# A change to a kernel

A Trainium2 kernel in raw Bass. Each change is traced through the code before it is run; then its result is given, and at the end why.

## The inputs

From the reference program:

~~~python
D_MODEL = 1024
BATCH = 1
SEQ = 256
DEPTH = 2
HEAD_DIM = 64
MLA_HEADS = 6
MLA_NOPE = 64
MLA_ROPE = 32
MLA_V = 64
MLA_QK = MLA_NOPE + MLA_ROPE
Q_LORA = 256
KV_LORA = 128
SWA_HEADS = 6
SWA_KV_HEADS = 2
SWA_GROUP = SWA_HEADS // SWA_KV_HEADS
WINDOW = 128
SB_HEADS = 4
BLOCK = 128
NUM_BUCKETS = 32
MAX_DISTANCE = 128
D_FF = 2816
ROPE_THETA = 10000.0
EPS = 1e-6
MLA_WIDTH = MLA_HEADS * MLA_V
SWA_WIDTH = SWA_HEADS * HEAD_DIM
SB_WIDTH = SB_HEADS * HEAD_DIM
D_MIX = MLA_WIDTH + SWA_WIDTH + SB_WIDTH
IN_SIZES = (Q_LORA, KV_LORA, MLA_ROPE,
            SWA_HEADS * HEAD_DIM, SWA_KV_HEADS * HEAD_DIM, SWA_KV_HEADS * HEAD_DIM,
            3 * SB_HEADS * HEAD_DIM)
D_IN = Q_LORA + KV_LORA + MLA_ROPE + (SWA_HEADS + 2 * SWA_KV_HEADS) * HEAD_DIM + 3 * SB_HEADS * HEAD_DIM
RET_HEADS = D_MODEL // 128
RET_QK_DIM = 64
RET_V_DIM = 128
RET_QK = RET_HEADS * RET_QK_DIM
RET_V = RET_HEADS * RET_V_DIM
CHUNK = 128
ROPE_BASE = 10000.0
POOL_WINDOWS = (2, 4, 8, 16)
def setup_inputs(seed=0):
    out = dict(first_inputs(seed))
    for name, value in second_inputs(seed + 1).items():
        if name != "x":
            out[name + "_2"] = value
    return out
def setup_inputs(seed=0):
    import zlib
    import numpy as np
    out = dict(_drawn_inputs(seed))
    spreads = {}
    factors = {'q_a_norm': 4.73,
     'mla_q_norm': 5.117,
     'mla_k_norm': 5.285,
     'swa_q_norm': 4.613,
     'swa_k_norm': 5.065,
     'sinks': 8.0,
     'b_ada_2': 4.198,
     'norm1_2': 8.0,
     'pool_scale_2': 3.045,
     'norm2_2': 7.736,
     'final_norm_2': 2.843}
    for name, (base, spread) in spreads.items():
        noise = np.random.default_rng([zlib.crc32(name.encode()), seed]).standard_normal(out[name].shape)
        drawn = base * np.exp(spread * noise) if base else spread * noise
        out[name] = __import__('jax').numpy.asarray(drawn.astype(out[name].dtype))
    for name, factor in factors.items():
        out[name] = (out[name] * factor).astype(out[name].dtype)
    return out
~~~

## The kernel

This version passes the check below. Parts that the changes do not touch are left out, as marked.

~~~python
from contextlib import ExitStack
import math
import numpy as np
import concourse.bass as bass
from concourse import mybir
F32 = mybir.dt.float32
F32R = mybir.dt.float32r
I32 = mybir.dt.int32
BF16 = mybir.dt.bfloat16
ALU = mybir.AluOpType
ACT = mybir.ActivationFunctionType
AX = mybir.AxisListType.X
P = 128
SEQ = 256
NT = SEQ // P
D = 1024
# ... lines 17 to 20 left out
MH, MQK, MNOPE, MROPE, MV = 6, 96, 64, 32, 64
QL, KVL = 256, 128
WH, WKV, HD = 6, 2, 64
# ... lines 24 to 30 left out
NBUCKET, MAXDIST = 32, 128
# ... lines 32 to 35 left out
SLOT = 1024
RING = 6
STRIPS = DFF // 256
UNITS_FFN = 4 * STRIPS + 2 * STRIPS
UNITS_MID1 = 16 + 2 + 2 + 8
UNITS_MID2 = 44 + 8 + 2 + 4 + 8
MOD_RING = 4
MOD_FIRST = [0, 9, 18, 24]
# ... lines 44 to 53 stand in the diff
def mod_slot(f, b):
    units = [m for m in range(8 * MOD_CHUNKS[f][0], 8 * MOD_CHUNKS[f][1]) if not on_pe(m)]
    to = [min(len(units), max(4 * e, len(units) * e // 10)) for e in (b - 1, b)]
    return units[to[0]:to[1]]
def mod_full(f, b):
    return [m // 8 for m in mod_slot(f, b) if m % 8 == 7 or on_pe(m + 1)]
def mod_source(chunk):
# ... lines 61 to 74 stand in the diff
A_S = 3072
A_X = 4608
A_MOD = A_X + 2048
A_BIAS = A_MOD + 4096
A_PROJ = A_X
A_QK = A_PROJ + NT * D_IN
# ... lines 81 to 97 left out
def constants():
    c = np.zeros((P, C_END), np.float32)
    i = np.arange(P)
    row, col = i[:, None], i[None, :]
# ... lines 102 to 122 left out
    ang = (np.arange(SEQ, dtype=np.float32)[:, None] * f[None, :]).astype(np.float64).reshape(NT, P, half)
    c[:, C_ROPE2:C_ROPE2 + 64] = np.cos(ang).transpose(1, 0, 2).reshape(P, 64)
    c[:, C_ROPE2 + 64:C_ROPE2 + 128] = np.sin(ang).transpose(1, 0, 2).reshape(P, 64)
    c2 = np.zeros((P, C2_END), np.float32)
# ... lines 127 to 131 left out
    for n, w in enumerate(POOLW):
# ... lines 133 to 135 left out
        c2[:, C2_POOL + 384 * n + 256:C2_POOL + 384 * (n + 1)] = m[P:, P:]
    return c, c2
V_C1, V_C2 = 240, 248
# ... lines 139 to 145 stand in the diff
X_PARTS = 4
X_GROUPS = ((0, 0, 2), (0, 2, 2), (0, 4, 4), (1, 0, 2), (1, 2, 2), (1, 4, 4))
X_BY_ACT = (2, 3, 4)
X_GROUP_OF = ((0, 1, 2, 2), (3, 4, 5, 5))
WARM = (4, 3)
TRB_LATENT = (0, 1)
TRB_MERGED = (4, 6, 5, 7)
PAIR_GROUPS = ((5, 2), (7, 2), (0, 2), (2, 2), (4, 1))
STRIP_BANKS = [2 * (s % 3) for s in range(7)] + [4, 6, 0, 2]
PREFETCH = 4
def need(eng, sem, value):
    if not isinstance(value, int) or value > 0:
        eng.wait_ge(sem, value)
def build(nc, A, out):
    with ExitStack() as ctx:
# ... lines 161 to 163 left out
        def S(name):
            if name not in sems:
                sems[name] = ctx.enter_context(nc.semaphore(name))
            return sems[name]
# ... lines 168 to 175 left out
        con = sb("con", [P, C_END])
        bias = sb("window_bias", [P, WH, 384])
        modacc = sb("mod_acc", [P, 2, D])
        modc = sb("mod_cols", [P, 8 * N_MOD])
        vec = sb("vectors", [P, 3 * P])
        silc = sb("silu_cond", [P, 16])
        gq96 = sb("gain_mla", [P, 2, MQK])
        gw64 = sb("gain_window", [P, 2, HD])
        sink = sb("sinks_row", [P, WH])
        rope1 = sb("rope_first", [P, 2, NT, 16])
        stat = sb("stat", [P, 96])
# ... lines 187 to 189 left out
        table_col = sb("table_col", [P, 1])
# ... lines 191 to 200 left out
        bank = [ctx.enter_context(nc.psum_tensor(f"bank{i}", [P, 512], F32)) for i in range(8)]
# ... lines 202 to 205 left out
        ident = con[:, C_ID:C_ID + P]
# ... lines 207 to 209 left out
        def ar(off, n):
            return arena[:, off:off + n]
# ... lines 212 to 216 left out
        modw = ar(A_MOD, MOD_RING * D).rearrange("p (r n) -> p r n", r=MOD_RING)
        xn = ar(A_X, 2048).rearrange("p (t n) -> p t n", t=NT)
        pos_i = ar(A_BIAS, 2).bitcast(I32)
        pos_q = ar(A_BIAS + 2, SEQ).bitcast(I32)
        pos_k = ar(A_BIAS + 258, 64).bitcast(I32).rearrange("p (t n) -> p t n", t=NT)
        relb, relb1 = ar(A_BIAS + 322, WH), ar(A_BIAS + 328, WH)
        posf_i, posf_q = ar(A_BIAS + 334, 2), ar(A_BIAS + 336, SEQ)
        posf_k = ar(A_BIAS + 592, 64).rearrange("p (t n) -> p t n", t=NT)
# ... lines 225 to 231 stand in the diff
        kv = ar(A_KV, NT * MH * 128).rearrange("p (t h n) -> p t h n", t=NT, h=MH)
        mlaT = ar(A_T, 12 * SEQ).rearrange("p (h n) -> p h n", h=12)
# ... lines 234 to 244 left out
        con2 = ar(A_C2, C2_END)
# ... lines 246 to 248 left out
        phases = []
# ... lines 250 to 272 left out
        def sum_bank(chunk):
            return 2 + chunk if chunk < MOD_CHUNKS[0][0] else MB
        def x_group(g, i):
            t, c0, w = X_GROUPS[g]
            return hf[:, i % 2, 0:P * w].rearrange("p (k n) -> p k n", k=w), (slice(c0, c0 + w), slice(P * t, P * (t + 1)))
        def x_is_scaled(eng, k, g):
            by = [i for i in range(len(X_GROUPS)) if (i in X_BY_ACT) == (g in X_BY_ACT)]
            eng.wait_ge(S("scaled_by_act" if g in X_BY_ACT else "scaled_by_dve"), len(by) * (k - 1) + by.index(g) + 1)
        def parts_at(tiles, c, w):
            return tiles[c // 2][:, c % 2:c % 2 + w, :].rearrange("p k n -> p (k n)")
# ... lines 283 to 325 stand in the diff
                    slot = n % RING
                    sp.wait_ge(S("lo_done"), n - RING + 2)
                    for half in range(2):
                        src = w.rearrange("(k p) (s n) -> p k s n", p=P, s=2)[:, 4 * h:4 * h + 4, half, col:col + 256]
                        dst = raw[:, slot:slot + 2, :].rearrange("p u (k s n) -> p (u k) s n", k=2, s=2)[:, :, half, :]
                        sp.dma_start(dst, src).then_inc(S(f"w_loaded{slot // 2}"), 16)
            def rows_pair(n, w, k0):
                slot = n % RING
                sp.wait_ge(S("lo_done"), n - RING + 2)
                for u in range(2):
                    src = w[k0 + u * P:k0 + (u + 1) * P, :]
                    sp.dma_start(raw[:, slot + u, :], src).then_inc(S(f"w_loaded{slot // 2}"), 16)
            def strip_pairs(n0, w, k_chunks, col, width):
                wv = w.rearrange("(k p) n -> p k n", p=P)
                for u in range(k_chunks // 2):
# ... lines 341 to 343 left out
                    dst = raw[:, nn % RING, 0:2 * width].rearrange("p (k n) -> p k n", k=2)
                    sp.dma_start(dst, wv[:, 2 * u:2 * u + 2, col:col + width]).then_inc(S(f"w_loaded{nn % RING // 2}"), 16)
            for kind, n0, a in phases:
# ... lines 347 to 373 left out
                else:
# ... lines 375 to 377 left out
                    for k in range(0, KD, 2):
                        if k == 4:
                            nn = n0 + 48
                            sp.wait_ge(S("lo_done"), nn - RING + 2)
                            for u in range(2):
                                dst = raw[:, (nn + u) % RING, 0:256].rearrange("p (g n) -> p g n", g=2)
# ... lines 384 to 389 left out
                        rows_pair(nn, A["w_pool_o_2"][l], P * k)
# ... lines 391 to 397 stand in the diff
                sp.dma_start(out[0, t * P:(t + 1) * P, :], xn[:, t, :]).then_inc(S("out_stored"), 16)
# ... lines 399 to 430 stand in the diff
        @block.scalar
        def _(act):
            seq = [0]
            def then(ins):
                seq[0] += 1
                ins.then_inc(S("act_step"), 1)
                act.wait_ge(S("act_step"), seq[0])
            def hi(slot, width, loaded, free):
                act.wait_ge(S(f"w_loaded{slot // 2}"), loaded)
                act.wait_ge(S("mm_done"), free)
# ... lines 441 to 453 stand in the diff
                    ins.then_inc(S("ss_ready"), 1)
            def root(k, t):
                act.wait_ge(S("ms_ready"), 2 * (k - 1) + t + 1)
                nc.scalar.activation(stat[:, 4 + t:5 + t], stat[:, 4 + t:5 + t], ACT.Sqrt).then_inc(S("rms_ready"), 1)
                act.wait_ge(S("rstd_ready"), 2 * (k - 1) + t + 1)
            def scale_x(t, h, sem):
                c = slice(512 * h, 512 * (h + 1))
                nc.scalar.activation(xn[:, t, c], x[:, t, c], ACT.Copy, scale=stat[:, 6 + t:7 + t]).then_inc(S(sem), 1)
            def x_scaled(a, banks, g):
                t, c0, w = X_GROUPS[g]
                act.wait_ge(S("tr_ready"), turned[0] + 2 * t + c0 // 4 + 1)
                need(act, S("hlo_done"), tr[0] - 1)
                for i in range(w):
                    c = c0 + i
                    ins = nc.scalar.activation(hf[:, tr[0] % 2, P * i:P * (i + 1)], bank[banks[2 * t + c // 4]][:, P * (c % 4):P * (c % 4 + 1)],
                                               ACT.Identity, scale=sclA[:, c:c + 1], bias=modc[:, 8 * a["mod"] + c:8 * a["mod"] + c + 1])
                ins.then_inc(S("scaled_by_act"), 1)
            def x_hi(g):
                src, at = x_group(g, tr[0])
                x_is_scaled(act, o_n[0], g)
                nc.scalar.activation(hhi[:, at[0], at[1]], src, ACT.Copy).then_inc(S("hhi_done"), 1)
                tr[0] += 1
# ... lines 476 to 489 left out
            def split_block0(after):
                kind, _, a = after
                act.wait_ge(S("scale_ready"), o_n[0])
                x_hi(0)
                x_hi(1)
                x_scaled(a, TRX_FFN if kind == "ffn" else TRX_MID, 2)
                x_hi(2)
            def split_block1(after):
                kind, _, a = after
                for g in (3, 4):
                    x_scaled(a, TRX_FFN if kind == "ffn" else TRX_MID, g)
                    x_hi(g)
                x_hi(5)
                turned[0] += 4
# ... lines 504 to 522 left out
            def prefetch(n, first=0):
# ... lines 524 to 541 stand in the diff
                    def silu(j, end):
                        act.wait_ge(S("mm_done"), end)
                        need(act, S("act_ready"), STRIPS * f + j)
                        for t in range(NT):
                            nc.scalar.activation(sg_t[:, t, :], bank[gu_banks(j)[t]][:, 0:256], ACT.Silu).then_inc(S("silu_done"), 1)
                    def act_hi(j, used):
                        act.wait_ge(S("actT_ready"), STRIPS * f + j + 1)
                        act.wait_ge(S("mm_done"), used)
# ... lines 550 to 777 left out
        def _(dve):
            V = nc.vector
            seq = [0]
            def then(ins):
                seq[0] += 1
                ins.then_inc(S("dve_step"), 1)
                dve.wait_ge(S("dve_step"), seq[0])
            def lo(slot, width, ready):
                dve.wait_ge(S("hi_done"), ready)
                V.tensor_tensor(wlo[:, slot, 0:width], raw[:, slot, 0:width], whi[:, slot, 0:width].bitcast(F32),
# ... lines 788 to 801 stand in the diff
                    need(dve, S("mod_summed"), chunk - 1)
                    V.tensor_scalar(acc, w, sc, None, ALU.mult).then_inc(S("mod_used"), 1)
                else:
                    dve.wait_ge(S("mod_used"), taken(m))
                    V.scalar_tensor_tensor(acc, w, sc, acc, ALU.mult, ALU.add).then_inc(S("mod_used"), 1)
            def mod_units(units):
                for m in units:
                    mod_unit(m)
            def mod_store(chunk):
                dve.wait_ge(S("mod_summed"), chunk + 1)
                at = slice(8 * chunk, 8 * (chunk + 1))
                eye = con[:, C_EYE:C_EYE + 32].unsqueeze(1).broadcast_to([P, 8, 32])
                V.tensor_tensor(modm[:, :, :], bank[sum_bank(chunk)][:, 0:256].rearrange("p (k j) -> p k j", k=8), eye, ALU.mult).then_inc(S("mod_masked"), 1)
                dve.wait_ge(S("mod_masked"), chunk + 1)
# ... lines 816 to 842 stand in the diff
                tmp = ar(A_T, 4 * heads * half).rearrange("p (q h n) -> p q h n", q=4, h=heads)
# ... lines 844 to 871 left out
            def x_scaled(a, banks, g):
                t, c0, w = X_GROUPS[g]
                dve.wait_ge(S("tr_ready"), turned[0] + 2 * t + c0 // 4 + 1)
                need(dve, S("hlo_done"), tr[0] + g - 1)
                for i in range(w):
                    c = c0 + i
                    ins = V.tensor_scalar(hf[:, (tr[0] + g) % 2, P * i:P * (i + 1)], bank[banks[2 * t + c // 4]][:, P * (c % 4):P * (c % 4 + 1)],
                                          sclA[:, c:c + 1], modc[:, 8 * a["mod"] + c:8 * a["mod"] + c + 1], ALU.mult, ALU.add)
                ins.then_inc(S("scaled_by_dve"), 1)
            def x_low(g):
                src, at = x_group(g, tr[0] + g)
                x_is_scaled(dve, scales[0], g)
                dve.wait_ge(S("hhi_done"), tr[0] + g + 1)
                V.tensor_tensor(hlo[:, at[0], at[1]], src, hhi[:, at[0], at[1]].bitcast(F32), ALU.subtract).then_inc(S("hlo_done"), 1)
# ... lines 886 to 930 left out
                V.tensor_tensor(x[:, t, c], x[:, t, c], xn[:, t, c], ALU.add).then_inc(S("x_done"), 1)
# ... lines 932 to 964 left out
            def scale_cols(a):
                dve.wait_ge(S("mod_stored"), a["mod"] + 2)
                sc = modc[:, 8 * (a["mod"] + 1):8 * (a["mod"] + 2)]
# ... lines 968 to 1015 stand in the diff
            for kind, n0, a in phases:
# ... lines 1017 to 1027 stand in the diff
                end = n0 + {"ffn": UNITS_FFN, "mid1": UNITS_MID1, "mid2": UNITS_MID2}[kind]
                after = phases[phase[0]] if phase[0] < len(phases) else None
                if kind == "ffn":
# ... lines 1031 to 1060 left out
                    boundary(phase[0], end, after, 2 if kind == "ffn" else 0)
                elif kind == "mid1":
                    m = mid1_n[0]
# ... lines 1064 to 1074 stand in the diff
                            V.tensor_copy(proj[:, 1, 512 * (s - 1):512 * s], bank[2 * (s - 1) + 1][:, :]).then_inc(S("strip_copied1"), 1)
                        if s == 1:
                            V.tensor_copy(latg[:, 0:2], vec[:, V_QA + 2 * l:V_QA + 2 * l + 2])
                            V.tensor_copy(latg[:, 2:3], vec[:, V_KVA + l:V_KVA + l + 1])
                        if s == 2:
                            dve.wait_ge(S("lat_sq"), m + 1)
                            V.tensor_scalar(stat[:, 8:10], stat[:, 8:10], 1.0 / QL, EPS, ALU.mult, ALU.add)
                            V.tensor_scalar(stat[:, 10:12], stat[:, 10:12], 1.0 / KVL, EPS, ALU.mult, ALU.add).then_inc(S("lat_ms"), 1)
# ... lines 1083 to 1159 left out
                    for h in range(12):
                        k = 12 * m + h
                        r = h % 2
                        dve.wait_ge(S("scores_ready"), k + 1)
# ... lines 1164 to 1171 stand in the diff
                        V.tensor_reduce(mx[:, 0:1], sc_t[:, r, 0:P], AX, ALU.max)
                        then(V.tensor_reduce(mx[:, 1:2], sc_t[:, r, P:384], AX, ALU.max))
                        if h < MH:
                            V.tensor_scalar(mx, mx, -1.0, None, ALU.mult).then_inc(S("max_ready"), 1)
                        else:
                            V.tensor_scalar(mx, mx, sink[:, h - MH:h - MH + 1], -1.0, ALU.max, ALU.mult).then_inc(S("max_ready"), 1)
# ... lines 1178 to 1327 left out
        def _(pe):
# ... lines 1329 to 1342 left out
            def keep_warm(count):
                for _ in range(count):
                    T.matmul(bank[5][:, :], zero_hi[:, 0:P], zero_hi[:, :], start=True, stop=True)
# ... lines 1346 to 1353 left out
            def last_rows(n, c, hi_, lo_):
                for t in range(NT):
                    for h in range(2):
                        for u in range(2):
                            if t == 0 and h == 0:
                                pe.wait_ge(S("lo_done"), n + u + 1)
                            wh = whi[:, (n + u) % RING, 512 * h:512 * (h + 1)]
                            wl = wlo[:, (n + u) % RING, 512 * h:512 * (h + 1)]
                            ins = products(bank[2 * t + h][:, :], c + u, t, wh, wl, False, u == 1, hi_, lo_)
# ... lines 1363 to 1380 stand in the diff
                    parts = src.rearrange("p (k r j) -> p r k j", r=4, j=32)
# ... lines 1382 to 1395 stand in the diff
                for c in range(0, chunks, 2):
# ... lines 1397 to 1411 left out
            def x_turn(t, banks):
                for h in range(2):
                    if t == 0:
                        pe.wait_ge(S("xn0_ready"), 2 * (ph[0] - 1) + h + 1)
                    else:
                        pe.wait_ge(S("xn1b_ready" if h else "xn1a_ready"), ph[0])
                    for i in range(4):
                        k = 4 * h + i
                        ins = T.transpose(bank[banks[2 * t + h]][:, P * i:P * (i + 1)], xn[:, t, P * k:P * (k + 1)], ident)
                    ins.then_inc(S("tr_ready"), 1)
            def first_strip(n, banks, trx):
                for t in range(NT):
                    for u in range(4):
# ... lines 1425 to 1433 left out
                        if t == 1:
                            ins.then_inc(S("mm_done"), 1)
                tr[0] += len(X_GROUPS)
            for kind, n0, a in phases:
                ph[0] += 1
# ... lines 1439 to 1449 stand in the diff
                    keep_warm(WARM[1])
                    first_strip(n0, strip_banks, trx)
# ... lines 1452 to 1486 left out
                    last_rows(c + 6, 0, ahi[:, 0], alo[:, 0])
# ... lines 1488 to 1504 stand in the diff
                        if u == 2:
# ... lines 1506 to 1508 left out
                    pe.wait_ge(S("hlo_done"), tr[0])
# ... lines 1510 to 1720 left out
INPUTS = ["x", "c", "positions", "rel_bias", "norm_g", "w_mod", "b_mod", "w_ffn1_gu", "w_ffn1_down", "w_in", "q_a_norm",
# ... lines 1722 to 1734 stand in the diff
    out = nc.dram_tensor("out_0", (1, SEQ, D), F32, kind="ExternalOutput").ap()
# ... lines 1736 to 1738 left out
~~~

## The check

Each version is built for the chip and then run in the instruction-level simulator with its race detector on. The run must end, and the outputs must be finite and agree with the reference within bounds. A version can fail by a data race, a semaphore race, a deadlock, NaN or inf, wrong values, a read of memory that it has not written, or a refusal by the build. The simulator fills memory that was never written with NaN and refuses most reads of bytes that still belong to an earlier tile.

## Change 1, to the kernel above

~~~diff
--- before.py
+++ after.py
@@ -44,10 +44,13 @@
 N_MOD = 30
 N_GATES = 10
 MOD_CHUNKS = [(2, 8), (8, 13), (13, 18), (18, 23), (23, 29), (29, 30)]
+MOD_FIRST_UNITS = 8 * MOD_CHUNKS[0][0]
 GATE_TURN = 4
 GATE_LOAD = 22
 def on_pe(m):
-    c0, c1 = next(c for c in [(0, 2)] + MOD_CHUNKS if 8 * c[0] <= m < 8 * c[1])
+    if m < MOD_FIRST_UNITS:
+        return True
+    c0, c1 = next(c for c in MOD_CHUNKS if 8 * c[0] <= m < 8 * c[1])
     return m % 8 == 7 and c1 - c0 > 5
 def taken(m):
     return sum(not on_pe(i) for i in range(m))
@@ -61,14 +64,14 @@
     if chunk < 18:
         return "w_mod", chunk // 9, D * (chunk % 9)
     return "w_ada_2", (chunk - 18) // 6, D * ((chunk - 18) % 6)
-C_ID, C_TRI, C_ONES = 0, 128, 256
-C_MASKC, C_MASKW, C_MASKS = 384, 768, 1152
-C_MASKA = 1536
-C_FREQ = 1920
-C_ROPE2 = C_FREQ + 16
-C_THR = C_ROPE2 + 4 * 32
-C_EYE = C_THR + 1
-C_END = C_EYE + 32
+C_ID, C_EYE, C_FREQ, C_THR, C_MASKW = 0, 128, 160, 176, 192
+C_FIRST = C_MASKW + 384
+C_TRI, C_ONES = C_FIRST, C_FIRST + 128
+C_MASKC = C_ONES + 128
+C_MASKS = C_MASKC + 384
+C_MASKA = C_MASKS + 384
+C_ROPE2 = C_MASKA + 384
+C_END = C_ROPE2 + 4 * 32
 C2_DECAY, C2_POOL = 0, RH * 256
 C2_END = C2_POOL + 4 * 384
 A_T = 0
@@ -139,7 +142,9 @@
 V_NORMG = 256
 V_N1, V_N2, V_ON = V_NORMG + 48, V_NORMG + 64, V_NORMG + 80
 V_QA, V_KVA, V_PS = V_NORMG + 96, V_NORMG + 100, V_NORMG + 102
-V_ROWS2 = V_PS + 8 - 256
+BIAS_AFTER = (3, 5, 8, 10, 12, 14)
+X_TURN_AFTER = 9
+TRX_FIRST = (0, 1, 6, 7)
 TRB = (6, 7, 4, 5)
 TRX_FFN = (6, 7, 0, 1)
 TRX_MID = (6, 7, 4, 5)
@@ -225,7 +230,8 @@
         bstep, ang = ar(A_BIAS + 656, WH), ar(A_BIAS + 662, 32).rearrange("p (t n) -> p t n", t=NT)
         bparts = ar(A_BIAS + 760, 10).bitcast(BF16)[:, 0:3 * WH].rearrange("p (q h) -> p q h", q=3)
         turns = ar(A_BIAS + 694, 64).rearrange("p (a t n) -> p a t n", a=2, t=NT)
-        reached = ar(A_T, 1024).bitcast(BF16).rearrange("p (k q) -> p k q", k=16)
+        turned_back = ar(A_BIAS + 770, 64).rearrange("p (a t n) -> p a t n", a=2, t=NT)
+        reached = [ar(A_T + 1024 * i, 1024).bitcast(BF16).rearrange("p (k q) -> p k q", k=16) for i in range(2)]
         proj = ar(A_PROJ, NT * D_IN).rearrange("p (t n) -> p t n", t=NT)
         qk1 = ar(A_QK, NT * 12 * MQK).rearrange("p (t h n) -> p t h n", t=NT, h=12)
         mix = ar(A_QK, 2048).rearrange("p (t n) -> p t n", t=NT)
@@ -283,43 +289,26 @@
         def hT_tiles(tile, dst0):
             return [tile[:, dst0 + c:dst0 + c + 2, :] for c in range(0, KD - dst0, 2)]
         latent_hi, latent_lo = [ahi[:, 0], kvhi], [alo[:, 0], kvlo]
-        rows = ar(A_X, 3 * P).rearrange("p (t n) -> p t n", t=3)
-        def load_rows(eng, first, end):
-            vectors = [
-                (0, 0, A["b_mod"][0].rearrange("(r n) -> r n", n=P), 72),
-                (0, 72, A["b_mod"][1].rearrange("(r n) -> r n", n=P)[0:56], 56),
-                (1, 0, A["b_mod"][1].rearrange("(r n) -> r n", n=P)[56:72], 16),
-                (1, 16, A["b_ada_2"].rearrange("l (r n) -> (l r) n", n=P), 96),
-                (1, V_C1 - P, A["c"].rearrange("a (r n) -> (a r) n", n=P), 8),
-                (1, V_C2 - P, A["c_2"].rearrange("a (r n) -> (a r) n", n=P), 8),
-                (2, 0, A["norm_g"].rearrange("l i (r n) -> (l i r) n", n=P), 48),
-                (2, V_N1 - 256, A["norm1_2"].rearrange("l (r n) -> (l r) n", n=P), 16),
-                (2, V_N2 - 256, A["norm2_2"].rearrange("l (r n) -> (l r) n", n=P), 16),
-                (2, V_ON - 256, A["out_norm"].rearrange("l (r n) -> (l r) n", n=P), 16),
-                (2, V_QA - 256, A["q_a_norm"].rearrange("l (r n) -> (l r) n", n=P), 4),
-                (2, V_KVA - 256, A["kv_a_norm"].rearrange("l (r n) -> (l r) n", n=P), 2),
-                (2, V_PS - 256, A["pool_scale_2"].rearrange("l (r n) -> (l r) n", n=P), 8),
-            ]
-            for tile, at, src, r in vectors[first:end]:
-                eng.dma_start(rows[at:at + r, tile, :], src).then_inc(S("rows_loaded"), 16)
+        def mod_load(eng, m):
+            name, layer, col = mod_source(m // 8)
+            k, was = m % 8, m - MOD_RING
+            if 0 <= was < MOD_FIRST_UNITS and was % 8 < 7:
+                eng.wait_ge(S("mod_read"), was - was // 8 + 1)
+            elif was >= 0 and on_pe(was):
+                eng.wait_ge(S("mod_summed"), was // 8 + 1)
+            else:
+                need(eng, S("mod_used"), taken(was + 1))
+            eng.dma_start(modw[:, m % MOD_RING, :], A[name][layer][k * P:(k + 1) * P, col:col + D]).then_inc(S(mod_sem(m)), 16)
+        def mod_sem(m):
+            return f"first_mod_loaded{m % MOD_RING}" if m < MOD_FIRST_UNITS else f"mod_loaded{m % MOD_RING}"
+        def mod_wait(eng, m):
+            loads = m // MOD_RING + 1
+            eng.wait_ge(S(mod_sem(m)), 16 * (loads if m < MOD_FIRST_UNITS else loads - MOD_FIRST_UNITS // MOD_RING))
         block = ctx.enter_context(nc.Block())
         @block.sync
         def _(sp):
-            load_rows(sp, 0, 6)
-            sp.dma_start(con[:, :], A["con"]).then_inc(S("const_loaded"), 16)
-            sp.dma_start(x[:, :, :], A["x"][0].rearrange("(t p) n -> p t n", p=P)).then_inc(S("x_loaded"), 16)
-            sp.dma_start(pos_i, A["positions"][0].rearrange("(t p) -> p t", p=P), allow_slow_non_contiguous=True).then_inc(S("pos_loaded"), 16)
-            sp.dma_start(pos_q, A["positions"][0].partition_broadcast(P)).then_inc(S("pos_loaded"), 16)
-            sp.wait_ge(S("zero_ready"), 2)
-            for g in range(4):
-                r = slice(NBUCKET * g, NBUCKET * (g + 1))
-                sp.dma_start(pos_k[r], A["positions"][0].rearrange("(t g n) -> g t n", t=NT, g=4)[g].partition_broadcast(NBUCKET)).then_inc(S("pos_loaded"), 16)
-                sp.dma_start(relb[r], A["rel_bias"]).then_inc(S("pos_loaded"), 16)
-                sp.dma_start(relb1[NBUCKET * g + 1:NBUCKET * (g + 1)], A["rel_bias"][0:NBUCKET - 1]).then_inc(S("pos_loaded"), 16)
-            for dst, src in ((gq96[:, 0, :], "mla_q_norm"), (gq96[:, 1, :], "mla_k_norm"),
-                             (gw64[:, 0, :], "swa_q_norm"), (gw64[:, 1, :], "swa_k_norm"), (sink[:, :], "sinks")):
-                sp.dma_start(dst, A[src][0].partition_broadcast(P)).then_inc(S("gains_loaded"), 16)
-            sp.wait_ge(S("mod_used"), 12)
+            for m in range(MOD_FIRST_UNITS):
+                mod_load(sp, m)
             def gu_strip(n0, w, col):
                 for h in range(2):
                     n = n0 + 2 * h
@@ -391,7 +380,7 @@
                     for k in range(0, KD, 2):
                         nn = n0 + 58 + k
                         rows_pair(nn, A["w_out_2"][l], P * k)
-            sp.wait_ge(S("x_done"), X_PARTS * (len(phases) + 1))
+            sp.wait_ge(S("x_done"), X_PARTS * len(phases))
             sp.dma_start(gate_b, A["final_norm_2"].partition_broadcast(P)).then_inc(S("final_gain"), 16)
             for t in range(NT):
                 sp.wait_ge(S("out_ready"), t + 1)
@@ -399,32 +388,57 @@
             sp.wait_ge(S("out_stored"), 16 * NT)
         @block.gpsimd
         def _(pool):
-            def mod_load(m):
-                name, layer, col = mod_source(m // 8)
-                k = m % 8
-                if m >= MOD_RING and on_pe(m - MOD_RING):
-                    pool.wait_ge(S("mod_summed"), (m - MOD_RING) // 8 + 1)
-                else:
-                    need(pool, S("mod_used"), taken(m - MOD_RING + 1))
-                pool.dma_start(modw[:, m % MOD_RING, :], A[name][layer][k * P:(k + 1) * P, col:col + D]).then_inc(S(f"mod_loaded{m % MOD_RING}"), 16)
             def gate_bcast(k):
                 pool.wait_ge(S("gate_copied"), k)
                 pool.dma_start(gate_dram[k - 1].rearrange("(r n) -> r n", n=P), gate_r[:, :]).then_inc(S("gate_written"), 16)
                 pool.wait_ge(S("gate_written"), 16 * k)
-                pool.wait_ge(S("x_done"), X_PARTS * k)
+                need(pool, S("x_done"), X_PARTS * (k - 1))
                 pool.dma_start(gate_b, gate_dram[k - 1].partition_broadcast(P)).then_inc(S("gate_ready"), 16)
-            for m in range(8 * MOD_CHUNKS[0][0]):
-                mod_load(m)
+            G = nc.gpsimd
+            steps = [0]
+            def then(ins):
+                steps[0] += 1
+                ins.then_inc(S("pool_step"), 1)
+                pool.wait_ge(S("pool_step"), steps[0])
+            def angles():
+                pool.wait_ge(S("pos_loaded"), 16)
+                pool.wait_ge(S("const_loaded"), 16)
+                then(G.tensor_copy(posf_i, pos_i))
+                for t in range(NT):
+                    ins = G.tensor_scalar(ang[:, t, :], con[:, C_FREQ:C_FREQ + 16], posf_i[:, t:t + 1], None, ALU.mult)
+                then(ins)
+                magic = 1.5 * 2.0 ** 23
+                c1 = 6.28125
+                c2 = float(np.float32(2 * math.pi - c1))
+                c3 = 2 * math.pi - c1 - c2
+                for s in range(2):
+                    ins = G.tensor_scalar(turns[:, s], ang, 1.0 / (2 * math.pi), 0.25 if s == 0 else 0.0, ALU.mult, ALU.add)
+                then(ins)
+                tf = turns.rearrange("p a t n -> p (a t n)")
+                then(G.tensor_scalar(tf, tf, magic, None, ALU.add))
+                then(G.tensor_scalar(tf, tf, magic, None, ALU.subtract))
+                for s in range(2):
+                    part = ang
+                    for c in (c1, c2, c3):
+                        then(G.tensor_scalar(turned_back[:, s], turns[:, s], c, None, ALU.mult))
+                        then(G.tensor_tensor(rope1[:, s], part, turned_back[:, s], ALU.subtract))
+                        part = rope1[:, s]
+                then(G.tensor_scalar(rope1[:, 0], rope1[:, 0], math.pi / 2, None, ALU.add))
+                r1 = rope1[:, :, :, :].rearrange("p a t n -> p (a t n)")
+                G.tensor_scalar(r1, r1, 3.1415925, -3.1415925, ALU.min, ALU.max).then_inc(S("angles_ready"), 1)
+            pool.dma_start(x[:, :, :], A["x"][0].rearrange("(t p) n -> p t n", p=P)).then_inc(S("x_loaded"), 16)
+            angles()
+            pool.wait_ge(S("hi_done"), RING + PREFETCH)
             f = 0
             for k, (kind, _, _) in enumerate(phases, 1):
                 if kind == "ffn":
-                    need(pool, S("x_done"), X_PARTS * k if k > 1 else 0)
+                    need(pool, S("x_done"), X_PARTS * (k - 1))
                     units = list(range(8 * MOD_CHUNKS[f][0], 8 * MOD_CHUNKS[f][1]))
                     for m in units[:GATE_LOAD]:
-                        mod_load(m)
+                        mod_load(pool, m)
                     gate_bcast(k)
                     for m in units[GATE_LOAD:]:
-                        mod_load(m)
+                        mod_load(pool, m)
                     f += 1
                 else:
                     gate_bcast(k)
@@ -441,13 +455,18 @@
                 nc.scalar.activation(whi[:, slot, 0:width], raw[:, slot, 0:width], ACT.Copy).then_inc(S("hi_done"), 1)
             def hi_static(n, width):
                 hi(n % RING, width, 32 * (n // RING), n - RING + 1)
-            load_rows(act, 6, 13)
-            act.wait_ge(S("vec_ready"), 1)
+            act.dma_start(vec[:, :], A["vectors"]).then_inc(S("vec_loaded"), 16)
+            act.dma_start(ar(A_BIAS, 334), A["pairs"]).then_inc(S("pos_loaded"), 16)
+            act.dma_start(con[:, 0:C_FIRST], A["con"][:, 0:C_FIRST]).then_inc(S("const_loaded"), 16)
+            act.wait_ge(S("vec_loaded"), 16)
             nc.scalar.activation(silc[:, 0:8], vec[:, V_C1:V_C1 + 8], ACT.Silu)
             nc.scalar.activation(silc[:, 8:16], vec[:, V_C2:V_C2 + 8], ACT.Silu).then_inc(S("cond_ready"), 1)
             tr, turned = [0], [0]
             def squares(k, t, h):
-                act.wait_ge(S("x_done"), X_PARTS * (k - 1) + 2 * t + h + 1)
+                if k == 1:
+                    act.wait_ge(S("x_loaded"), 16)
+                else:
+                    act.wait_ge(S("x_done"), X_PARTS * (k - 2) + 2 * t + h + 1)
                 c = slice(512 * h, 512 * (h + 1))
                 ins = nc.scalar.activation(xn[:, t, c], x[:, t, c], ACT.Square, scale=D ** -0.5, accum_out=stat[:, 2 * t + h:2 * t + h + 1])
                 if h == 1:
@@ -524,18 +543,38 @@
                 for u in range(first, PREFETCH if n < total_units else 0):
                     hi_static(n + u, SLOT)
                 nc.scalar.activation(table_col[:, :], ones_col, ACT.Sqrt)
+            def first_phase(a):
+                act.wait_ge(S("angles_ready"), 1)
+                r1 = rope1[:, :, :, :].rearrange("p a t n -> p (a t n)")
+                nc.scalar.activation(r1, r1, ACT.Sin).then_inc(S("rope_ready"), 1)
+                act.wait_ge(S("const_loaded"), 16)
+                nc.scalar.activation(table_col[:, :], ident[:, 0:1], ACT.Silu)
+                hi_static(RING, SLOT)
+                act.wait_ge(S("scale_ready"), 1)
+                x_hi(0)
+                x_hi(1)
+                hi_static(RING + 1, SLOT)
+                x_scaled(a, TRX_FIRST, 2)
+                x_hi(2)
+                hi_static(RING + 2, SLOT)
+                x_scaled(a, TRX_FIRST, 3)
+                x_hi(3)
+                hi_static(RING + 3, SLOT)
+                x_scaled(a, TRX_FIRST, 4)
+                x_hi(4)
+                x_hi(5)
+                turned[0] += 4
+                act.dma_start(con[:, C_FIRST:], A["con"][:, C_FIRST:]).then_inc(S("const_loaded"), 16)
+                for dst, src in ((gq96[:, 0, :], "mla_q_norm"), (gq96[:, 1, :], "mla_k_norm"),
+                                 (gw64[:, 0, :], "swa_q_norm"), (gw64[:, 1, :], "swa_k_norm"), (sink[:, :], "sinks")):
+                    act.dma_start(dst, A[src][0].partition_broadcast(P)).then_inc(S("gains_loaded"), 16)
             norm_stage(1, None)
-            prefetch(RING)
-            act.wait_ge(S("angles_ready"), 1)
-            r1 = rope1[:, :, :, :].rearrange("p a t n -> p (a t n)")
-            nc.scalar.activation(r1, r1, ACT.Sin).then_inc(S("rope_ready"), 1)
             for kind, n0, a in phases:
                 o_n[0] += 1
                 if o_n[0] > 1:
                     norm_stage(o_n[0], (kind, n0, a))
                 else:
-                    split_block0((kind, n0, a))
-                    split_block1((kind, n0, a))
+                    first_phase(a)
                 if kind == "ffn":
                     f = ffn_n[0]
                     ffn_n[0] += 1
@@ -788,14 +827,13 @@
                                 ALU.subtract).then_inc(S("lo_done"), 1)
             def lo_static(n, width):
                 lo(n % RING, width, n + 1)
-            V.memset(stat[:, 0:4], 0.0).then_inc(S("lo_done"), RING)
-            V.memset(stat[:, 4:8], 0.0).then_inc(S("mm_done"), RING)
-            V.memset(stat[:, 8:12], 0.0).then_inc(S("hi_done"), RING)
+            V.memset(stat[:, 84:88], 0.0).then_inc(S("lo_done"), RING)
+            V.memset(stat[:, 88:92], 0.0).then_inc(S("mm_done"), RING)
+            V.memset(stat[:, 92:96], 0.0).then_inc(S("hi_done"), RING)
             V.memset(zero_hi[:, :].bitcast(F32), 0.0).then_inc(S("zero_ready"), 1)
-            V.memset(relb1, 0.0).then_inc(S("zero_ready"), 1)
             def mod_unit(m):
                 chunk, k = m // 8, m % 8
-                dve.wait_ge(S(f"mod_loaded{m % MOD_RING}"), 16 * (m // MOD_RING + 1))
+                mod_wait(dve, m)
                 w, acc = modw[:, m % MOD_RING, :], modacc[:, chunk % 2, :]
                 sc = silc[:, (8 if chunk >= 18 else 0) + k:(8 if chunk >= 18 else 0) + k + 1]
                 if k == 0:
@@ -816,27 +854,18 @@
                 V.tensor_reduce(modr[:, :], modm[:, :, :], AX, ALU.add).then_inc(S("mod_reduced"), 1)
                 dve.wait_ge(S("mod_reduced"), chunk + 1)
                 V.tensor_tensor(modc[:, at], modr[:, :], vec[:, at], ALU.add).then_inc(S("mod_stored"), 1)
-            for t in range(3):
-                dve.wait_ge(S("vecT_ready"), t + 1)
-                r = P if t < 2 else V_ROWS2
-                ins = V.tensor_copy(vec[:, t * P:t * P + r], bank[t][:, 0:r])
-            ins.then_inc(S("vec_ready"), 1)
-            def window_bias(n):
-                for q in range(6):
-                    need(dve, S("bias_summed"), q)
-                    q0, kb, c0 = (0, P, P)[q // 2], (0, 0, 1)[q // 2], 16 * (q % 2)
-                    V.tensor_tensor(reached, posf_q[:, q0:q0 + P].unsqueeze(1).broadcast_to([P, 16, P]),
-                                    posf_k[:, kb, c0:c0 + 16].unsqueeze(2).broadcast_to([P, 16, P]), ALU.is_ge).then_inc(S("reached"), 1)
-                    if q < 4:
-                        lo_static(n + q, SLOT)
-                    dve.wait_ge(S("bias_summed"), q + 1)
-                    for g in range(4):
-                        c = P * (q // 2) + 32 * g + c0
-                        ins = V.tensor_reduce(bias[:, :, c:c + 16], bank[4 + g][:, 0:288].rearrange("p (k q h) -> p h k q", q=3, h=WH), AX, ALU.add)
-                    ins.then_inc(S("bias_taken"), 1)
-                dve.wait_ge(S("bias_taken"), 6)
-                V.tensor_tensor(bias[:, :, :], bias[:, :, :], con[:, C_MASKW:C_MASKW + 384].unsqueeze(1).broadcast_to([P, WH, 384]), ALU.add)\
-                    .then_inc(S("bias_taken"), 1)
+            def bias_reach(q):
+                need(dve, S("bias_summed"), q - 1)
+                q0, kb, c0 = (0, P, P)[q // 2], (0, 0, 1)[q // 2], 16 * (q % 2)
+                V.tensor_tensor(reached[q % 2], posf_q[:, q0:q0 + P].unsqueeze(1).broadcast_to([P, 16, P]),
+                                posf_k[:, kb, c0:c0 + 16].unsqueeze(2).broadcast_to([P, 16, P]), ALU.is_ge).then_inc(S("reached"), 1)
+            def bias_take(q):
+                dve.wait_ge(S("bias_summed"), q + 1)
+                for g in range(4):
+                    c = P * (q // 2) + 32 * g + 16 * (q % 2)
+                    ins = V.tensor_tensor(bias[:, :, c:c + 16], bank[4 + g][:, 0:96].rearrange("p (k h) -> p h k", h=WH),
+                                          con[:, C_MASKW + c:C_MASKW + c + 16].unsqueeze(1).broadcast_to([P, WH, 16]), ALU.add)
+                ins.then_inc(S("bias_taken"), 1)
             tr, turned = [0], [0]
             cnt = {}
             def rope(tiles, cos, sin, heads, half, sem):
@@ -968,48 +997,33 @@
                 scales[0] += 1
                 V.scalar_tensor_tensor(sclA[:, :], sc, 1.0, vec[:, a["g"]:a["g"] + 8], ALU.add, ALU.mult).then_inc(S("scale_ready"), 1)
                 dve.wait_ge(S("scale_ready"), scales[0])
-            dve.wait_ge(S("cond_ready"), 1)
-            mod_units(range(0, 8))
-            dve.wait_ge(S("x_loaded"), 16)
-            V.memset(stat[:, 16:20], 0.0).then_inc(S("x_done"), X_PARTS)
-            dve.wait_ge(S("pos_loaded"), 14 * 16)
+            dve.wait_ge(S("vec_loaded"), 16)
+            dve.wait_ge(S("pos_loaded"), 16)
             dve.wait_ge(S("const_loaded"), 16)
-            V.tensor_copy(posf_i, pos_i)
             V.tensor_copy(posf_q, pos_q)
             V.tensor_copy(posf_k, pos_k)
             then(V.tensor_tensor(bstep, relb, relb1, ALU.subtract))
-            freq = con[:, C_FREQ:C_FREQ + 16]
-            for t in range(NT):
-                ins = V.tensor_scalar(ang[:, t, :], freq, posf_i[:, t:t + 1], None, ALU.mult)
             then(V.tensor_scalar(posf_q, posf_q, con[:, C_THR:C_THR + 1], None, ALU.subtract))
             for q in range(3):
                 then(V.tensor_copy(bparts[:, q, :], bstep))
                 if q < 2:
                     then(V.tensor_tensor(bstep, bstep, bparts[:, q, :], ALU.subtract))
-            magic = 1.5 * 2.0 ** 23
-            c1 = 6.28125
-            c2 = float(np.float32(2 * math.pi - c1))
-            c3 = 2 * math.pi - c1 - c2
-            for s in range(2):
-                V.tensor_scalar(turns[:, s], ang, 1.0 / (2 * math.pi), 0.25 if s == 0 else 0.0, ALU.mult, ALU.add)
-            then(V.memset(stat[:, 12:16], 0.0))
-            tf = turns.rearrange("p a t n -> p (a t n)")
-            then(V.tensor_scalar(tf, tf, magic, None, ALU.add))
-            then(V.tensor_scalar(tf, tf, magic, None, ALU.subtract))
-            for s in range(2):
-                then(V.scalar_tensor_tensor(rope1[:, s], turns[:, s], -c1, ang, ALU.mult, ALU.add))
-                then(V.scalar_tensor_tensor(rope1[:, s], turns[:, s], -c2, rope1[:, s], ALU.mult, ALU.add))
-                then(V.scalar_tensor_tensor(rope1[:, s], turns[:, s], -c3, rope1[:, s], ALU.mult, ALU.add))
-            then(V.tensor_scalar(rope1[:, 0], rope1[:, 0], math.pi / 2, None, ALU.add))
-            r1 = rope1[:, :, :, :].rearrange("p a t n -> p (a t n)")
-            V.tensor_scalar(r1, r1, 3.1415925, -3.1415925, ALU.min, ALU.max).then_inc(S("angles_ready"), 1)
+            bias_reach(0)
+            bias_reach(1)
+            bias_take(0)
+            bias_reach(2)
+            bias_take(1)
             x_stats(1, 0)
             x_stats(1, 1)
             x_scale1(1)
+            bias_reach(3)
+            bias_take(2)
             mod_store(0)
-            mod_units(range(8, 16))
-            for u in range(PREFETCH):
-                lo_static(RING + u, SLOT)
+            bias_reach(4)
+            bias_take(3)
+            bias_reach(5)
+            bias_take(4)
+            bias_take(5)
             mod_store(1)
             phase = [0]
             ffn_n, mid1_n, mid2_n = [0], [0], [0]
@@ -1017,11 +1031,17 @@
                 phase[0] += 1
                 if phase[0] == 1:
                     scale_cols(a)
-                    x_scaled(a, TRX_FFN, 0)
-                    x_scaled(a, TRX_FFN, 1)
-                    for g in range(4):
-                        x_low(g)
-                    x_scaled(a, TRX_FFN, 5)
+                    x_scaled(a, TRX_FIRST, 0)
+                    x_scaled(a, TRX_FIRST, 1)
+                    x_low(0)
+                    lo_static(n0, SLOT)
+                    x_low(1)
+                    lo_static(n0 + 1, SLOT)
+                    x_low(2)
+                    lo_static(n0 + 2, SLOT)
+                    x_low(3)
+                    lo_static(n0 + 3, SLOT)
+                    x_scaled(a, TRX_FIRST, 5)
                     x_low(4)
                     x_low(5)
                     x_split_done()
@@ -1064,11 +1084,8 @@
                     l = a["l"]
                     mid1_n[0] += 1
                     widths = [512, 512, D_IN - 1536]
-                    if m == 0:
-                        dve.wait_ge(S("hlo_done"), tr[0])
-                        window_bias(n0 + 4)
                     for s in range(3):
-                        for u in range(0 if s == 0 or (s == 1 and m == 0) else 4):
+                        for u in range(4 if s else 0):
                             lo_static(n0 + 4 * s + u, 2 * widths[s])
                         if s >= 1:
                             dve.wait_ge(S("mm_done"), n0 + 4 * s)
@@ -1164,8 +1181,9 @@
                         if h >= 2:
                             dve.wait_ge(S("probsT_ready"), k - 1)
                         mask = con[:, C_MASKC:C_MASKC + 384] if h < MH else bias[:, h - MH, :]
-                        if m == 0 and h == MH:
-                            dve.wait_ge(S("bias_taken"), 7)
+                        if m == 0 and h == 0:
+                            dve.wait_ge(S("const_loaded"), 32)
+                            dve.wait_ge(S("bias_taken"), 6)
                         scale = MQK ** -0.5 if h < MH else HD ** -0.5
                         then(V.scalar_tensor_tensor(sc_t[:, r, :], bank[r][:, 0:384], scale, mask, ALU.mult, ALU.add))
                         mx = nmax[:, 2 * h:2 * h + 2]
@@ -1363,18 +1381,13 @@
                         if t == 0 or h == 0:
                             ins.then_inc(S("acc_done"), 1)
                 ins.then_inc(S("mm_done"), 2)
-            pe.wait_ge(S("const_loaded"), 16)
-            pe.wait_ge(S("rows_loaded"), 13 * 16)
-            for t in range(3):
-                r = P if t < 2 else V_ROWS2
-                T.transpose(bank[t][:, 0:r], rows[0:r, t, :], ident[0:r, 0:r]).then_inc(S("vecT_ready"), 1)
             def mod_sum(chunk):
                 m = 8 * chunk + 7
                 pe.wait_ge(S("mod_used"), taken(m + 1))
-                need(pe, S("mod_stored"), chunk)
+                pe.wait_ge(S("mod_stored"), chunk)
                 terms = [(ones[:, 0:32], modacc[:, chunk % 2, :])]
                 if on_pe(m):
-                    pe.wait_ge(S(f"mod_loaded{m % MOD_RING}"), 16 * (m // MOD_RING + 1))
+                    mod_wait(pe, m)
                     at = (8 if chunk >= 18 else 0) + 7
                     terms.append((silc[:, at:at + 1].broadcast_to([P, 32]), modw[:, m % MOD_RING, :]))
                 for j, (col, src) in enumerate(terms):
@@ -1382,14 +1395,22 @@
                     for r in range(4):
                         ins = T.matmul(bank[sum_bank(chunk)][32 * r:32 * (r + 1), 0:256], col, parts[:, r], start=j == 0, stop=j == len(terms) - 1)
                 ins.then_inc(S("mod_summed"), 1)
+            def mod_unit(m):
+                chunk, k = m // 8, m % 8
+                mod_wait(pe, m)
+                parts = modw[:, m % MOD_RING, :].rearrange("p (k r j) -> p r k j", r=4, j=32)
+                for r in range(4):
+                    ins = T.matmul(bank[sum_bank(chunk)][32 * r:32 * (r + 1), 0:256], silc[:, k:k + 1].broadcast_to([P, 32]), parts[:, r],
+                                   start=k == 0, stop=k == 7)
+                ins.then_inc(S("mod_summed" if k == 7 else "mod_read"), 1)
             def bias_pass(q):
                 pe.wait_ge(S("reached"), q + 1)
                 need(pe, S("bias_taken"), q)
                 for k in range(16):
-                    for g in range(4):
-                        r = slice(NBUCKET * g, NBUCKET * (g + 1))
-                        ins = T.matmul(bank[4 + g][:, 3 * WH * k:3 * WH * (k + 1)], reached[r, k, :], bparts[r].rearrange("p q h -> p (q h)"),
-                                       start=True, stop=True)
+                    for part in range(3):
+                        for g in range(4):
+                            r = slice(NBUCKET * g, NBUCKET * (g + 1))
+                            ins = T.matmul(bank[4 + g][:, WH * k:WH * (k + 1)], reached[q % 2][r, k, :], bparts[r, part, :], start=part == 0, stop=part == 2)
                 ins.then_inc(S("bias_summed"), 1)
             tr = [0]
             def transposes(src, chunks, banks=TRB, halves=None):
@@ -1439,11 +1460,19 @@
                 trx = TRX_FFN if kind == "ffn" else TRX_MID
                 strip_banks = gu_banks(0) if kind == "ffn" else (0, 1)
                 if ph[0] == 1:
-                    mod_sum(0)
-                    x_turn(0, trx)
-                    x_turn(1, trx)
-                    mod_sum(1)
+                    pe.wait_ge(S("cond_ready"), 1)
+                    for u in range(MOD_FIRST_UNITS):
+                        mod_unit(u)
+                        if u in BIAS_AFTER:
+                            bias_pass(BIAS_AFTER.index(u))
+                        if u == X_TURN_AFTER:
+                            pe.wait_ge(S("const_loaded"), 16)
+                            x_turn(0, TRX_FIRST)
+                    pe.wait_ge(S("bias_taken"), 6)
+                    x_turn(1, TRX_FIRST)
+                    keep_warm(WARM[0])
                     first_strip(n0, strip_banks, None)
+                    pe.wait_ge(S("const_loaded"), 32)
                 else:
                     keep_warm(WARM[0])
                     x_turn(0, trx)
@@ -1488,17 +1517,9 @@
                 elif kind == "mid1":
                     m = mid1_n[0]
                     mid1_n[0] += 1
-                    if m == 0:
-                        bias_pass(0)
                     for u in range(4):
                         n = n0 + 4 + u
                         strip_unit(n % RING, n + 1, u, u == 3, (2, 3), 512)
-                        if m == 0:
-                            bias_pass(u + 1)
-                    if m == 0:
-                        bias_pass(5)
-                    if m == 0:
-                        pe.wait_ge(S("bias_taken"), 6)
                     gate_turn(a["mod"] + 2, a["mod"] + 3, 5)
                     for u in range(4):
                         n = n0 + 8 + u
@@ -1722,13 +1743,30 @@
           "kv_a_norm", "w_uq", "w_ukv", "mla_q_norm", "mla_k_norm", "swa_q_norm", "swa_k_norm", "sinks", "out_norm",
           "w_out", "w_ffn2_gu", "w_ffn2_down", "c_2", "w_ada_2", "b_ada_2", "norm1_2", "w_in_2", "w_ret_o_2",
           "w_pool_grp_2", "pool_scale_2", "w_pool_o_2", "w_out_2", "norm2_2", "w_ffn_in_2", "w_ffn_out_2", "final_norm_2"]
+VECTORS = [(0, "b_mod"), (144, "b_ada_2"), (V_C1, "c"), (V_C2, "c_2"), (V_NORMG, "norm_g"), (V_N1, "norm1_2"), (V_N2, "norm2_2"),
+           (V_ON, "out_norm"), (V_QA, "q_a_norm"), (V_KVA, "kv_a_norm"), (V_PS, "pool_scale_2")]
+def vector_columns(inputs):
+    rows = np.zeros((3 * P, P), np.float32)
+    for at, name in VECTORS:
+        v = np.asarray(inputs[name]).reshape(-1, P)
+        rows[at:at + len(v)] = v
+    return rows.T
+def pair_columns(inputs):
+    pos = np.asarray(inputs["positions"])[0].astype(np.int32)
+    rel = np.asarray(inputs["rel_bias"])
+    by_group = np.repeat(pos.reshape(NT, 4, NBUCKET).transpose(1, 0, 2).reshape(4, NT * NBUCKET), NBUCKET, axis=0)
+    ints = np.concatenate([pos.reshape(NT, P).T, np.tile(pos[None], (P, 1)), by_group], axis=1)
+    below = np.concatenate([np.zeros((1, WH), np.float32), rel[:NBUCKET - 1]])
+    return np.concatenate([np.ascontiguousarray(ints).view(np.float32), np.tile(rel, (4, 1)), np.tile(below, (4, 1))], axis=1)
 def kernel(**inputs):
     import concourse.bacc as bacc
     from concourse.bass_utils import run_bass_kernel_spmd
     nc = bacc.Bacc("TRN2", target_bir_lowering=False, num_devices=1)
     arrays, A = {}, {}
     con, con2 = constants()
-    for name, a in [(k, inputs[k]) for k in INPUTS] + [("con", con), ("con2", con2)]:
+    laid = {k: inputs[k] for k in INPUTS if k not in ("positions", "rel_bias") and k not in [name for _, name in VECTORS]}
+    laid["vectors"], laid["pairs"] = vector_columns(inputs), pair_columns(inputs)
+    for name, a in list(laid.items()) + [("con", con), ("con2", con2)]:
         a = np.ascontiguousarray(a)
         arrays["in_" + name] = a
         A[name] = nc.dram_tensor("in_" + name, a.shape, mybir.dt.from_np(a.dtype), kind="ExternalInput").ap()
~~~

### Trace

1. Hunks in order.
- `on_pe` becomes true for m < 16. Constant columns are reordered with C_FIRST = 576. TRX_FIRST = (0,1,6,7) and BIAS_AFTER are new.
- `turned_back` is at A_BIAS+770..834. `reached` becomes two buffers at A_T 0..1024 and 1024..2048.
- The rows loads are replaced by `vectors` and `pairs`. SP loads mod units 0..15, Pool the rest.
- `x_done` thresholds drop by X_PARTS. Pool computes the angles and loads x. ACT loads vec, pairs and con in two parts, and gains `first_phase`.
- DVE moves its dummy memsets to stat 84:96, splits the bias work into reach/take, and drops its first 16 mod units.
- PE gains `mod_unit`, accumulates the bias parts, and drops the row transposes. The mid1 bias work goes.
- The host gains `vector_columns` and `pair_columns`.

2. Mod ring, writer side. m=4: was=0, wait `mod_read` 0-0+1 = 1. m=10: was=6, wait 7. m=11: was=7, `mod_summed` 1. m=12: was=8, wait 8-1+1 = 8, which is seven reads of chunk 0 plus unit 8. m=15: was=11, wait 11. Pool: m=16 waits 12, m=18 waits 14, m=19 waits `mod_summed` 2, m=20 waits `mod_used` taken(17)=1. PE increments `mod_read` for k<7 and `mod_summed` for k=7, so every slot is consumed before reload.

3. Mod ring, reader side. `first_mod_loaded3` for m=15 waits 64, the fourth load. m=16 has loads=5, less 16//4, so 16 on `mod_loaded0`. m=23: loads 6-4 = 2, so 32. SP and Pool use different semaphores. Each slot has one DMA in flight, as the Trainium skill's DMA page asks for a shared count. DVE's m=17 waits `mod_used` taken(17)=1, given by m=16. These close.

4. PE sums. `mod_unit` writes bank 2 (chunk 0) or 3 (chunk 1), quadrant r, with start at k=0 and stop at k=7. The Trainium skill's PSUM page clears bits per bank and written quadrant, so the four interleaved r groups do not disturb each other. Bias and transposes between them use banks 4..7 and 0,1. The result has the same layout as `mod_sum`, so the eye mask in `mod_store` still fits. `silc` is guarded by `cond_ready`. DVE lost its own wait, but DVE's first mod unit follows `mod_store(1)`, which waits on PE, which waited on ACT.

5. Bias pipeline. `bias_reach(2)` waits `bias_summed` 1 before reusing buffer 0; `bias_reach(5)` waits 4 for buffer 1. PE pass q waits `reached` q+1 and `bias_taken` q. By hand: reach 0,1; pass 0 after unit 3; take 0; pass 1 after unit 5; reach 2; take 1; pass 2 after unit 8. DVE then runs x_stats and `x_scale1`, reach 3, take 2; PE runs x_turn(0) after unit 9, then pass 3 after unit 10. DVE takes 3, reaches 5, takes 4 and 5 as passes 4 and 5 come after units 12 and 14. `mod_store(0)` wants only unit 7. No wait points forward.

6. Does accumulating three parts spoil a bank? Columns are 6k..6k+6, and each k finishes part 0,1,2 before k+1 starts. A later start clears bits, not data, and no other group is open in that bank. The four row tiles use four different banks. Take reads 0:96 as (k h), 16×6, and adds the mask at c = 128(q//2)+32g+16(q%2), the old column. It ends at 192+384 = 576 = C_FIRST, inside the first con load. One PSUM input, fp32 output in SBUF: legal.

7. Banks for x. x_turn(0) writes 0,1 at unit 9, untouched until then. x_turn(1) writes 6,7 after `bias_taken` 6. `keep_warm` writes bank 5, also after that wait; `zero_hi` was memset earlier in DVE's FIFO than those takes. `gu_banks` is left out. Even if it names 0,1, could the first strip overwrite tile 0 too soon? The strip needs the hlo of tile 0, made from `hf` after banks 0,1 are read: group 0's low alone does not cover group 2. The wait lines in `first_strip` are left out. TRX_FFN put tile 1 in banks 0,1 while a later phase's strip for tile 0 runs, which argues that 0,1 are not its first bank. Not settled by a printed line, though consistent.

8. `hf` placement is left out; the old wait on `hlo_done` before `reached` hints that it shares A_T. ACT's `x_scaled(…,2)` could start at `tr_ready` 2, before passes 3..5 finish reading `reached`. It sits behind `scale_ready` 1, issued after `bias_take(5)`, hence after the last pass. DVE's own x_scaled also follows it. Closed.

9. Startup weave. ACT: hi 6; `scale_ready`; x_hi 0,1; hi 7; x_scaled 2 (hlo_done 1); x_hi 2; hi 8; x_scaled 3 (hlo_done 2); x_hi 3; hi 9; x_scaled 4 (3); x_hi 4,5. DVE: scaled 0,1; low 0; lo 6 (hi_done 7); low 1; lo 7 (8); low 2; lo 8 (9); low 3; lo 9 (10); scaled 5 (hlo_done 4); low 4,5. Each DVE wait meets an earlier ACT item and conversely. ACT's hi 6 needs SP weights, behind mod load 15, needing PE unit 11. That needs x_turn(0) and passes 0..3, fed by `norm_stage(1)` and DVE, both before any hi wait. Pool's wait of `hi_done` 10 is 6+4 and comes after `angles`. No cycle.

10. con in two loads on one semaphore. The second DMA follows x_hi(5), which needs x_turn(1), after PE's wait of 16. DVE and ACT have waited 16 already, and Pool's wait precedes `angles_ready`, which ACT passed. So 16 cannot be met by mixed increments. PE waits 32 before its later `ones` uses, and DVE waits 32 before MASKC. ACT's `ones_col` at a later prefetch comes after `mm_done` values PE gives past its wait. Whether `norm_stage(1, None)` reads it is left out; the new table load deliberately reads `ident[:, 0:1]` after waiting.

11. Angles on Pool. Each dependent pair is separated by `then`; paired writes use the last increment and work on the same partitions. The Trainium skill's hazard concerns partitions written by a different core, absent here. The mathematics is ang - turns·c1 - turns·c2 - turns·c3, as before; the 8-bit c1 keeps its product exact for modest turns. All operands are SBUF. `turned_back` begins where bparts ends (770), and its end 834 overlaps no printed live tile.

12. Host data. pairs: 2+256+64+6+6 = 334, matching pos_i, pos_q, pos_k, relb, relb1; group rows repeat 32 times, and `below` begins with zero. vectors: 144+96 = 240, c at 240, c_2 at 248, the last row 358+8 = 366 < 384, transposed to [128,384]. Hidden uses of the removed A names cannot be checked.

13. `x_done`. squares for k=2, t=0, h=0 waits 1, the first part of phase 1; for k=1 it waits `x_loaded` 16. The final wait is 4·len(phases). Pool's gate k waits 4(k-1): gate 1 none, gate 2 four. These match the lost seed. `stat` 0:4 needs no memset if accum_out writes it, which reuse in later phases without clearing supports.

14. Mid1. PE no longer runs bias passes there; DVE lo for s=1 now runs in the ordinary loop, four units, the same count. `bias_taken` 6 and con 32 are awaited at h=0.

15. Weighing. No printed line breaks. The riskiest new access is `hf` and the transpose banks against the bias work, closed by `scale_ready` after `bias_take(5)` and by PE's `bias_taken` 6. Remaining doubt lies in left-out lines: `gu_banks`, `norm_stage`, other `x_done` or `zero_ready` waits. The forecast is a pass.

Verdict before the run: it passes the check (chance of passing: 80 in 100).

### Result

The version passed the check. It also gave the right result on a Trainium2 chip.

## Why change 1 passed

A near version failed with a data race:

~~~text
PsumBankConflict: PSUM bank conflict (core 0): DVE READ(bank4) and the earlier PE WRITE(bank4) both use PSUM bank 4, partitions 0-31, and nothing orders them: the earlier instruction is PE instruction #221 and engine DVE is only synchronized with PE instructions through #208.
Prior Instruction I-9068 :  PE Matmult out=[dt.float32@bank4_set+256:[[512, 128], [1, 6]]] in=[dt.bfloat16@arena_set+23030:[[30720, 32], [1, 6]], dt.bfloat16@arena_set+2048:[[30720, 32], [1, 128]]] start_tensor_calc=False stop_tensor_calc=False tile_size=(32, 128) tile_position=(0, 0) 
[cut]
~~~

From that version to this one (the hunks that bear on the fault; 5 others are left out):

~~~diff
--- before.py
+++ after.py
@@ -859,5 +864,5 @@
                 for g in range(4):
                     c = P * (q // 2) + 32 * g + 16 * (q % 2)
-                    ins = V.tensor_tensor(bias[:, :, c:c + 16], bank[4 + g][:, 256 * (q % 2):256 * (q % 2) + 96].rearrange("p (k h) -> p h k", h=WH),
+                    ins = V.tensor_tensor(bias[:, :, c:c + 16], bank[4 + g][:, 0:96].rearrange("p (k h) -> p h k", h=WH),
                                           con[:, C_MASKW + c:C_MASKW + c + 16].unsqueeze(1).broadcast_to([P, WH, 16]), ALU.add)
                 ins.then_inc(S("bias_taken"), 1)
@@ -1401,11 +1406,10 @@
             def bias_pass(q):
                 pe.wait_ge(S("reached"), q + 1)
-                need(pe, S("bias_taken"), q - 1)
+                need(pe, S("bias_taken"), q)
                 for k in range(16):
-                    at = 256 * (q % 2) + WH * k
                     for part in range(3):
                         for g in range(4):
                             r = slice(NBUCKET * g, NBUCKET * (g + 1))
-                            ins = T.matmul(bank[4 + g][:, at:at + WH], reached[q % 2][r, k, :], bparts[r, part, :], start=part == 0, stop=part == 2)
+                            ins = T.matmul(bank[4 + g][:, WH * k:WH * (k + 1)], reached[q % 2][r, k, :], bparts[r, part, :], start=part == 0, stop=part == 2)
                 ins.then_inc(S("bias_summed"), 1)
             tr = [0]
~~~

The easiest place to break was the reuse of banks 4 to 7 by `bias_pass` and `bias_take`. Pass q writes `bank[4 + g][:, WH * k:WH * (k + 1)]` and take q reads columns 0:96 of the same banks. `need(pe, S("bias_taken"), q)` holds PE until take q-1 has finished, and `dve.wait_ge(S("bias_summed"), q + 1)` holds DVE until pass q has finished, so the two engines alternate.

The near version put odd passes at column 256 and waited only for `q - 1`. Its columns were disjoint, but pass q could write while take q-1 read the same bank. The message shows this: a PE write at `bank4_set+256` with 6 columns, which is an odd pass, k = 0. The input at `arena_set+2048` is `reached[1]`, and `arena_set+23030` is part 1 of `bparts` (2·(10752+760)+6). The DVE read is likely take 0 against pass 1, since the message does not name the reading instruction.

The deciding rule comes from the message and from the Trainium skill's PSUM page: two engines conflict on one bank and 32-partition quadrant, whatever the columns. That page says the chip raises an error rather than stalling. The near version on a chip is not run.

The trace in hindsight. The forecast was right. Step 5 decided it with "PE pass q waits `reached` q+1 and `bias_taken` q"; step 6 gave the columns. Neither stated that the same-bank rule makes that wait necessary, and step 15 ranked other accesses as riskiest. Step 7 on `gu_banks` and `first_strip`, step 8 on where `hf` lies, step 9 on `norm_stage`, and step 13 on `accum_out` without a memset rested on left-out lines or a guess. The pass settles that the simulator found no fault there, and the chip's result was also right.

To carry over. When a change double-buffers PSUM by columns inside one bank and relaxes the wait between a TensorE writer and a VectorE reader, check ordering by bank and quadrant, because disjoint columns do not separate the engines.
